# A change to a kernel

A Trainium2 kernel in raw Bass. Each change is traced through the code before it is run; then its result is given, and at the end why.

## The inputs

From the reference program:

~~~python
D_MODEL = 1024
BATCH = 1
SEQ = 2048
DEPTH = 1
DEC_BATCH = 8
DEC_SEQ = 8
PAST_LEN = 4096
PAGE_SIZE = 128
N_MIXERS = 4
W_GRP = D_MODEL // N_MIXERS
D_IN = 9 * W_GRP
LRU_HEADS = 4
LRU_HD = W_GRP // LRU_HEADS
LRU_CONV = 4
LRU_C = 8.0
SCONV_W = 3
S5_CH = 16
S5_GROUPS = W_GRP // S5_CH
S5_STATE = 64
ATT_HEADS = 4
HEAD_DIM = W_GRP // ATT_HEADS
PATTERNS = ((128, 1), (512, 4), (2048, 16))
MAX_WINDOW = 2048
Q_BLK = 128
REL_BUCKETS = 32
REL_MAX_DIST = 2048
N_GROUPS = 4
EXP_PER_GROUP = 8
N_EXPERTS = N_GROUPS * EXP_PER_GROUP
TOP_K = 2
D_EXPERT = 512
MOE_BLK = 128
EPS = 1e-6
NEG = -1e30
kernel_name = 'hybrid_parallel_groups_decode_step'
~~~

The reference program's inputs, by name, type and shape:

~~~text
x_prompt: float32 [1, 2048, 1024]
x_sample: float32 [8, 8, 1024]
c_prompt: float32 [1, 1024]
c_sample: float32 [8, 1024]
state_lru_h: float32 [1, 8, 256]
state_lru_conv: float32 [1, 8, 3, 256]
state_sconv: float32 [1, 8, 2, 256]
state_s5_re: float32 [1, 8, 16, 64]
state_s5_im: float32 [1, 8, 16, 64]
cache_win_k: float32 [1, 8, 2048, 4, 64]
cache_win_v: float32 [1, 8, 2048, 4, 64]
rel_bias: float32 [32, 4]
mod_w: float32 [1, 1024, 6144]
mod_b: float32 [1, 6144]
norm_mix: float32 [1, 1024]
norm_ffn: float32 [1, 1024]
w_in: float32 [1, 1024, 2304]
lru_conv_w: float32 [1, 4, 256]
lru_conv_b: float32 [1, 256]
lru_wa: float32 [1, 4, 64, 64]
lru_ba: float32 [1, 256]
lru_wx: float32 [1, 4, 64, 64]
lru_bx: float32 [1, 256]
lru_lambda: float32 [1, 256]
sconv_w: float32 [1, 3, 256]
s5_log_dt: float32 [1, 16]
s5_a_re: float32 [1, 16, 64]
s5_a_im: float32 [1, 16, 64]
s5_b_re: float32 [1, 16, 64, 16]
s5_b_im: float32 [1, 16, 64, 16]
s5_c_re: float32 [1, 16, 16, 64]
s5_c_im: float32 [1, 16, 16, 64]
s5_d: float32 [1, 256]
s5_glu_w: float32 [1, 256, 512]
s5_glu_b: float32 [1, 512]
q_norm: float32 [1, 64]
k_norm: float32 [1, 64]
out_norm: float32 [1, 1024]
w_out: float32 [1, 1024, 1024]
router_g_w: float32 [1, 1024, 4]
router_g_b: float32 [1, 4]
router_e_w: float32 [1, 1024, 32]
router_e_b: float32 [1, 32]
moe_w_gate: float32 [1, 32, 1024, 512]
moe_w_up: float32 [1, 32, 1024, 512]
moe_w_down: float32 [1, 32, 512, 1024]
~~~

## The kernel

This version passes the check below. Parts that the changes do not touch are left out, as marked.

~~~python
from contextlib import ExitStack
import numpy as np
import concourse.bass as bass
from concourse import mybir
F32 = mybir.dt.float32
I32 = mybir.dt.int32
ALU = mybir.AluOpType
ACT = mybir.ActivationFunctionType
AX = mybir.AxisListType
P = 128
D = 1024
KT = D // P
TP = 2048
NB, NS = 8, 8
T = TP + NB * NS
W = 256
NT = -(-T // P)
# ... lines 18 to 22 left out
NC = NCP + NB
GH = 8
# ... lines 25 to 44 left out
HB = 64
RUNB = T // 128 + 1
NBLK = 32 * RUNB + 1
LOW, HIGH = slice(0, HB), slice(HB, P)
# ... lines 49 to 66 left out
def ring_plan(schedule, tiles):
    base, n = {}, 0
    for step in schedule:
        base[step] = n
        n += tiles.get(step[0], 0)
    return base
def build(nc, A, O):
    with ExitStack() as ctx:
        sems = {}
        def S(name):
            name = AGAIN.get(name, name)
            if name not in sems:
                sems[name] = ctx.enter_context(nc.semaphore(name))
            return sems[name]
        def linker(eng, name):
            count = [0]
            def link(ins):
                count[0] += 1
                ins.then_inc(S(name), 1)
                eng.wait_ge(S(name), count[0])
            return link
        arena = ctx.enter_context(nc.sbuf_tensor("arena", [P, 53200], F32))
        top = [0]
        def take(n, at=None):
            if at is None:
                at = top[0]
                top[0] += n
            assert at + n <= 53200, (at, n)
            return arena[:, at:at + n]
        bank = [ctx.enter_context(nc.psum_tensor(f"bank{i}", [P, 512], F32)) for i in range(8)]
# ... lines 97 to 107 left out
        lg = take(NT * 36).rearrange("p (i n) -> p i n", i=NT)
        zero = lg.rearrange("p i n -> p (i n)")[:, 0:512]
        s5_at = top[0]
# ... lines 111 to 115 left out
        ff_at = top[0]
        ff = take(GH * 9 * 16).rearrange("p (g d c) -> p g d c", g=GH, d=9)
        toep = take(GH * P).rearrange("p (g m) -> p g m", g=GH)
        emat_at = top[0]
        emat = take(GH * P).rearrange("p (g m) -> p g m", g=GH)
        emat2 = take(GH * P).rearrange("p (g m) -> p g m", g=GH)
        hfin_at = top[0]
# ... lines 123 to 125 left out
        h_at = top[0]
        hT = take(KT * T).rearrange("p (k t) -> p k t", k=KT)
        w_at = top[0]
        wz = take(3 * 1024).rearrange("p (n k m) -> p n k m", n=3, k=KT)
        zst = take(2 * T).rearrange("p (n t) -> p n t", n=2)
        m_at = top[0]
        BW = 2144
        buf = [take(BW) for _ in range(9)]
        m_end = top[0]
# ... lines 135 to 137 left out
        v_at = top[0]
# ... lines 139 to 147 left out
        top[0] = s5_at + 3072
        grow = take(3072).rearrange("p (n d) -> p n d", n=3)
        ts = take(2056, s5_at + 3072)
        mw = take(48).rearrange("p (n h) -> p n h", n=12)
# ... lines 152 to 155 left out
        assert top[0] <= h_at
        top[0] = h_at
# ... lines 158 to 160 left out
        kc_at = top[0]
# ... lines 162 to 165 left out
        vc_at = top[0]
        xt = take(2 * 1024).rearrange("p (n d) -> p n d", n=2)
        x1 = take(2 * 1024).rearrange("p (n d) -> p n d", n=2)
        h2 = take(2 * 1024).rearrange("p (n d) -> p n d", n=2)
        h2T = take(2 * 1024).rearrange("p (n k t) -> p n k t", n=2, k=KT)
        vc = take(2 * 2560, vc_at).rearrange("p (n k c) -> p n k c", n=2, k=10)
        vn = take(512, vc_at + 5120).rearrange("p (b c) -> p b c", b=2)
# ... lines 173 to 178 stand in the diff
        nrow = take(1024)
        assert top[0] <= m_at
        top[0] = m_at
# ... lines 182 to 184 left out
        grow_s = take(3072, m_at).rearrange("p (n d) -> p n d", n=3)
# ... lines 186 to 189 left out
        assert top[0] <= 53200
# ... lines 191 to 193 left out
        top[0] = rt_at
        tri = take(P)
        io32 = take(32)
        oh1, oh2, em, tt, R = (take(P).rearrange("p (i e) -> p i e", i=4) for _ in range(5))
# ... lines 198 to 202 left out
        pay = take(NT * 8).bitcast(I32).rearrange("p (i k w) -> p i k w", i=NT, k=2)
        payf = take(NT * 8, top[0] - NT * 8).rearrange("p (i k w) -> p i k w", i=NT, k=2)
        slot = take(24).rearrange("p (n i k) -> p n i k", n=3, k=2)
        rowi = take(NT * 2).bitcast(I32).rearrange("p (i k) -> p i k", k=2)
# ... lines 207 to 210 left out
        assert top[0] <= kc_at
# ... lines 212 to 215 left out
        yb = take(2 * 1024, vc_at + 6144).rearrange("p (s d) -> p s d", s=2)
# ... lines 217 to 219 left out
        top[0] = s5_at
# ... lines 221 to 223 left out
        hh = take(512)
# ... lines 225 to 230 left out
        cur_at = top[0]
# ... lines 232 to 234 left out
        assert top[0] <= h_at
# ... lines 236 to 259 left out
        att_d = dram("att_d", (2, TP, 264))
# ... lines 261 to 266 left out
        def tile(i):
            return ([("qkv", i)] if i < NT else []) + ([("qkn", i - 1)] if 1 <= i <= NT else []) + ([("qkt", i - 2)] if i >= 2 else [])
        SCHEDULE = [("mod",), ("norm1",), *(("z", i, c) for c in range(3) for i in range(2)), ("modp", 0),
# ... lines 270 to 280 left out
        BLOCKS = []
        for c in range(4):
            for n in range(4 * c, 4 * c + 4):
                k0 = max(n - 1, 0)
                BLOCKS.append((0, c, slice(n * QB, (n + 1) * QB), slice(k0 * QB, (n + 1) * QB), range(k0, n + 1)))
            for r in range(4):
                BLOCKS.append((1, c, slice(r + 4 * QB * c, r + 4 * (QB * (c + 1) - 1) + 1, 4),
                               slice(r, r + 4 * (QB * (c + 1) - 1) + 1, 4), range(4 * r, 4 * r + c + 1)))
        NU = 4 * len(BLOCKS)
        def unit(u):
            pair = [("au", u), ("au", u + 1)] if u % 2 == 0 else []
            return [(f, n) for f, n in [("ao", u - 3), *pair, ("at", u - 1), ("ap", u - 2)] if 0 <= n < NU]
        VPART = ((0, 4), (4, 8), (8, 11))
        def sample(u):
            out = []
            if u in (28, 56):
                out.append(("so", u // 28 - 1))
            hf, n = divmod(u, 28)
            if hf < 2:
                for f, first in (("sS", 3), ("sV", 18)):
                    for p in range(2):
                        if 0 <= n - first - 6 * p < 3:
                            out.append((f, 2 * hf + p, n - first - 6 * p))
                if n == 13:
                    out += [("sB", hf), ("sE", hf)]
                if 15 <= n < 18:
                    out.append(("sT", hf, n - 15))
            return out
        def tiles(i, j):
            out = [[("pe", i - 1, 1), ("x", i - 1), ("m1", i + 1)],
# ... lines 311 to 314 left out
                   [("mo", i + 1)],
# ... lines 316 to 326 stand in the diff
                out.append(("pre",))
# ... lines 328 to 335 left out
        ROUTE.setdefault((NT + 1, 2), []).extend([("w1",)] + [(f, 4) for f in RSTEPS] + [("ut",)])
        FIRST_ROW = 48
        for u in range(FIRST_ROW + 8 * (NT + 4)):
            i, j = divmod(u - FIRST_ROW, 8)
            SCHEDULE += unit(u) + sample(u) + (tiles(i - 2, j) if i >= 0 else [])
        B7 = {s: n for n, s in enumerate(s for s in SCHEDULE if s[0] in ("mo", "t", "l", "rk"))}
        SCHEDULE += [("moe",)]
        def batch(b):
            return range(4 * b, min(4 * b + 4, NT))
        ZN = {s[1:]: n for n, s in enumerate(s for s in SCHEDULE if s[0] == "z")}
        TILES = {"A": 10, "s5prep": 4, "s5a": 4, "s5b": 5, "s5c": 8, "outA": 5, "outB": 5, "outC": 5, "glu": 10, "qkt": 1, "tab": 7}
        base = ring_plan(SCHEDULE, TILES)
# ... lines 348 to 367 left out
        def barrier(eng):
# ... lines 369 to 377 left out
                    eng.sem_inc(S("second_part"), 1)
# ... lines 379 to 384 stand in the diff
            for name, before, n in signals:
# ... lines 386 to 402 left out
        def _(sp):
# ... lines 404 to 469 left out
            def qkt(step, i):
                r, t0 = rows(i), i * P
# ... lines 472 to 475 left out
            def bar(step, n):
                if n == 1:
                    for q in range(3):
                        sp.wait_ge(S(f"st_k{q}"), 16 * len(range(q, NT, 3)))
                    sp.wait_ge(S("st_qkT"), 16 * NT)
# ... lines 481 to 505 left out
            def ldq(step, c):
# ... lines 507 to 509 left out
                sp.wait_ge(S("st_qkT"), 16 * min(4 * c + 4, NT))
# ... lines 511 to 517 left out
            def att_out(step, u):
                if u % 4 == 3:
# ... lines 520 to 523 left out
                    sp.dma_start(dst, ost[:, bk % 2]).then_inc(S(f"st_att{bk % 2}"), 16)
            def smp_out(step, hf):
# ... lines 526 to 537 stand in the diff
                    sp.wait_ge(S("st_smp"), 32)
                    for b in range(NB):
# ... lines 540 to 551 stand in the diff
                    sp.wait_ge(S("x1_ready"), i - 1)
                sp.dma_start(xt[0:r, i % 2], A["x"][t0:t0 + r]).then_inc(S(f"ld_xt{i % 2}"), 16)
            def sample_rows(out, c, done):
                rows_of = mod_d[1:9, c * D:(c + 1) * D]
# ... lines 556 to 567 stand in the diff
            def weights_of(e, free):
                s = e % 2
# ... lines 570 to 574 left out
            def pre(step):
                sp.wait_ge(S("att_s"), NU)
                sp.wait_ge(S("att_pv"), NU)
                weights_of(0, None)
            def stored(step):
# ... lines 580 to 584 left out
                sp.wait_ge(S("b7_free"), B7["l", NT - 1] + 1)
                weights_of(1, None)
                sp.dma_start(grow_s[0:64, 0], O["y"][TP:T]).then_inc(S("ld_fin"), 16)
                sample_rows(grow_s[0:64, 1], 5, "ld_fin")
# ... lines 589 to 595 left out
            run({"mod": mod, "modp": modp, "z": z, "wq": wq, "qkv": qkv, "qkt": qkt, "tabl": tabl, "tabs": tab, "ldq": ldq, "bar": bar,
                 "ao": att_out, "so": smp_out, "ma": row_att, "mx": row_in, "xt": row_x, "st": row_out, "grow": grows,
                 "pre": pre, "w1": stored, "moe": moe})
        @block.gpsimd
        def _(pool):
# ... lines 601 to 612 left out
            def load_xa(j):
                xa = ztile(XA, j)
                pool.dma_start(buf[5][:, 3:3 + TP], xa[:, 0:TP]).then_inc(S("ld_lru"), 16)
                pool.dma_start(buf[5][:, 3 + TP:3 + TP + 88].rearrange("p (b s) -> p b s", b=NB)[:, :, 3:11],
                               xa[:, TP:T].rearrange("p (b s) -> p b s", b=NB)).then_inc(S("ld_lru"), 16)
            def load_ga(j):
                pool.dma_start(buf[6][:, 0:T], ztile(GA, j)).then_inc(S("ld_ga"), 16)
            def gluo(step):
                pool.wait_ge(S("mx_full"), base["glu", 1] + 10)
                load_xa(0)
                load_ga(0)
            def conv(step, j):
                rows, st = slice(j * P, j * P + P), stage_a(j)
# ... lines 626 to 630 left out
                pool.dma_start(O["p_lru_conv"][rows], st[:, 9:12]).then_inc(S("st_mix"), 16)
                pool.dma_start(O["s_lru_conv"][rows], st[:, 12:36].rearrange("p (b s) -> p b s", b=NB)).then_inc(S("st_mix"), 16)
# ... lines 633 to 636 left out
            def scan(step, j):
                rows, st = slice(j * P, j * P + P), stage_a(j)
                pool.wait_ge(S("lru_h"), j + 1)
                pool.dma_start(O["p_lru_h"][rows], st[:, 0:1], allow_slow_non_contiguous=True).then_inc(S("st_mix"), 16)
                pool.dma_start(O["s_lru_h"][rows], st[:, 1:9]).then_inc(S("st_mix"), 16)
# ... lines 642 to 645 left out
            def sconv(step, j):
                rows, st = slice(j * P, j * P + P), stage_b(j)
# ... lines 648 to 650 left out
                pool.dma_start(O["p_sconv"][rows], st[:, 0:2]).then_inc(S("st_mix"), 16)
                pool.dma_start(O["s_sconv"][rows], st[:, 2:18].rearrange("p (b s) -> p b s", b=NB)).then_inc(S("st_mix"), 16)
# ... lines 653 to 655 left out
            def outA(step):
                pool.wait_ge(S("mx_full"), base["outA",] + 5)
# ... lines 658 to 674 left out
            def s5_out(step, j):
                pool.wait_ge(S("s5_y"), j + 1)
                pool.wait_ge(S("s5_fin"), j + 1)
                yb = buf[7 + j][:, 0:GH * NC].rearrange("p (g n) -> p g n", g=GH)
                yd = y5_d[j].rearrange("(g c) (s n) -> s c g n", c=SC, s=CL)
                for s in range(CL):
                    pool.dma_start(yd[s], yb[16 * s:16 * s + 16]).then_inc(S("st_y5"), 16)
# ... lines 682 to 701 left out
            def smp(step):
# ... lines 703 to 712 left out
                def values(b):
# ... lines 714 to 716 left out
                    pool.dma_start(vn[0:8, b % 2], O["v"][TP + 8 * b:TP + 8 * b + 8]).then_inc(S(f"ld_vc{b % 2}"), 16)
# ... lines 718 to 722 left out
                pool.dma_start(nrow, A["nffn"].broadcast_to([P, D])).then_inc(S("ld_rows"), 16)
# ... lines 724 to 727 left out
                for q, c in enumerate((2, 4, 3)):
                    pool.dma_start(grow[:, q], mod_d[0:1, c * D:(c + 1) * D].broadcast_to([P, D])).then_inc(S("ld_rows"), 16)
            def rinit(step):
                pool.wait_ge(S("att_pT"), NU)
                pool.wait_ge(S("att_pv"), NU)
                link(pool.memset(dflt, 0))
                link(pool.iota(dflt[:, :, 1], pattern=[[0, NBLK - 1]], base=T, channel_multiplier=1))
# ... lines 735 to 745 stand in the diff
                link(pool.affine_select(out=tri, in_=tri, compare_op=ALU.is_gt, fill=0.0, base=0, pattern=[[1, P]], channel_multiplier=-1))
                pool.sem_inc(S("route_const"), 1)
            def scatter(step, b):
                if b == 0:
                    pool.wait_ge(S("st_dflt"), 32)
# ... lines 751 to 757 stand in the diff
            def moe(step):
# ... lines 759 to 771 left out
                def add(n, s):
# ... lines 773 to 783 left out
                    pool.indirect_dma_start(out=O["y"], out_offset=bass.IndirectOffsetOnAxis(ap=sidx[:, s:s + 1], axis=0),
                                            in_=yb[:, s], in_offset=None, compute_op=ALU.add).then_inc(S("acc"), 16)
# ... lines 786 to 794 left out
                pool.wait_ge(S("st_tok"), 16 * 2 * NT)
# ... lines 796 to 812 left out
                pool.dma_start(grow_s[0:64, 2], O["y"][T + P:T + P + 64]).then_inc(S("ld_sums"), 16)
                pool.wait_ge(S("y_fin"), 1)
                pool.dma_start(O["y"][TP:T], grow_s[0:64, 2]).then_inc(S("st_fin"), 16)
# ... lines 816 to 819 left out
        def _(act):
# ... lines 821 to 825 left out
            def s5par(step):
# ... lines 827 to 831 left out
                link(act.activation(s5p[:, 13], s5p[:, 4], ACT.Exp, scale=float(CL)))
# ... lines 833 to 836 left out
            def norm1(step):
# ... lines 838 to 845 left out
                def rstd(*cs):
                    for c in cs:
                        t0, w = CHUNKS[c]
                        act.wait_ge(S("norm1_mm"), c + 1)
                        link(act.activation(rst1[:, t0:t0 + w], bank[SUMB[c]][:, 0:w], ACT.Ln, bias=eps_c, scale=1.0 / D))
                    t = slice(CHUNKS[cs[0]][0], CHUNKS[cs[-1]][0] + CHUNKS[cs[-1]][1])
                    link(act.activation(rst1[:, t], rst1[:, t], ACT.Exp, scale=-0.5))
                    act.sem_inc(S("norm1_rstd"), len(cs))
                def affine(c):
# ... lines 855 to 857 left out
                    for k in range(AFK):
                        link(act.activation(hT[:, k, t0:t0 + w], hT[:, k, t0:t0 + w], ACT.Identity,
                                            bias=modT[:, k, 0:1], scale=1.0))
# ... lines 861 to 918 left out
            def s5_out(step, j):
                for g in range(GH):
                    n = base[step] + g
# ... lines 922 to 930 left out
            def glu(step, h):
                for m in (2 * h, 2 * h + 1):
                    for c, (t0, w) in enumerate(CHUNKS):
                        n = base[step] + 5 * (m % 2) + c
# ... lines 935 to 945 left out
            def out(step):
                act.wait_ge(S("mixer_done"), done_before(step[0]))
                for c, (t0, w) in enumerate(CHUNKS):
                    n = base[step] + c
                    act.wait_ge(S("mx_full"), n + 1)
                    link(act.activation(buf[2][:, t0:t0 + w], mx(n)[:, 0:w], ACT.Ln, bias=eps_c, scale=1.0 / W))
                    act.sem_inc(S(f"mx_free{n % RB}"), 1)
                link(act.activation(buf[2][:, 0:T], buf[2][:, 0:T], ACT.Exp, scale=-0.5))
                act.sem_inc(S("out_rstd"), 1)
            def qkv(step, i):
                r, t0 = rows(i), i * P
# ... lines 957 to 966 left out
            def qkn(step, i):
                r = rows(i)
# ... lines 969 to 971 left out
            def qkt(step, i):
                r = rows(i)
                n = base[step]
# ... lines 975 to 985 left out
            def tab(step):
                for c in range(7):
                    w = min(512, L1 + L2 + L3 - 512 * c)
                    n = base[step] + c
# ... lines 990 to 999 left out
            def att_turned(step, u):
                if u % 2:
                    w = 128 * len(BLOCKS[u // 4][4])
                    act.wait_ge(S("att_pT"), u + 1)
                    if u >= 4:
                        act.wait_ge(S("att_pv"), u - 3)
# ... lines 1006 to 1011 left out
            def smp_turned(step, hf, q):
# ... lines 1013 to 1015 left out
                if q == 2:
# ... lines 1017 to 1033 stand in the diff
                for k in range(2):
                    link(act.activation(odt[:, i % 2, k, 0:r], bank[7][:, k * P:k * P + r], ACT.Copy, scale=V("out_norm", 6 + k)))
# ... lines 1036 to 1042 stand in the diff
                    act.wait_ge(S("b7_full"), B7["t", i - 2, 1] + 1)
# ... lines 1044 to 1061 stand in the diff
            def gate_exp(step, b):
# ... lines 1063 to 1076 left out
            def moe(step):
# ... lines 1078 to 1081 left out
                def silu(n):
# ... lines 1083 to 1089 left out
                    with act.Else():
                        ready()
                        act.activation(gs[LOW], bank[2][HIGH, :], ACT.Silu).then_inc(S("silu"), 1)
                def out(n, s):
# ... lines 1094 to 1097 left out
                    with act.If(entry(act, two, n) > 0):
                        ready()
                        act.copy(yb[:, s, 512:1024], bank[5][:, :]).then_inc(S("yA"), 1)
                    with act.Else():
                        ready()
                        act.copy(yb[LOW, s, 512:1024], bank[5][HIGH, :]).then_inc(S("yA"), 1)
                def scale(n, s):
# ... lines 1105 to 1107 left out
                    act.activation(fac, g2p, ACT.Identity, bias=curf[:, s, 1:2], scale=curf[:, s, 0:1]).then_inc(S("fac_ready"), 1)
                def body(it):
                    last = isinstance(it, int) and it == LAST
                    for s in range(2):
# ... lines 1112 to 1116 left out
                        scale(n, s)
# ... lines 1118 to 1129 left out
        def _(dve):
            link = linker(dve, "dve_own")
            TT, STT, TS = dve.tensor_tensor, dve.scalar_tensor_tensor, dve.tensor_scalar
            def bc(ap, w):
                return ap.unsqueeze(2).broadcast_to([ap.shape[0], ap.shape[1], w])
            def s5par(step):
# ... lines 1136 to 1142 left out
                def reduce_angle(dst, shift):
                    link(TS(dst, ang, shift, None, ALU.add))
                    link(TS(mag, dst, float(0.5 / np.pi), 12582912.0, ALU.mult, ALU.add))
                    link(TS(mag, mag, 12582912.0, None, ALU.subtract))
                    link(STT(dst, mag, -6.28125, dst, ALU.mult, ALU.add))
                    link(STT(dst, mag, float(-(2 * np.pi - 6.28125)), dst, ALU.mult, ALU.add))
# ... lines 1149 to 1445 left out
            def gluy(step):
                dve.wait_ge(S("ld_glu"), 16 * 5)
                for j in range(2):
                    y, u = buf[j][:, 0:T], buf[2 + j][:, 0:T]
                    link(STT(y, u, V("s5_d", j), y, ALU.mult, ALU.add))
# ... lines 1451 to 1458 left out
            def out(step):
                row = {"outAn": 0, "outBn": 2, "outCn": 4}[step[0]]
                dve.wait_ge(S("out_rstd"), OUTN[step[0][:-1]])
                for j in range(2):
                    o = buf[OUTS[step[0][3]][j]][:, 0:T]
                    link(STT(o, o, V("out_norm", row + j), buf[2][:, 0:T], ALU.mult, ALU.mult))
                dve.sem_inc(S("out_normed"), 1)
                dve.sem_inc(S("mixer_done"), 1)
            def qkv(step, i):
                r = rows(i)
# ... lines 1469 to 1476 left out
            def qkn(step, i):
                r = rows(i)
# ... lines 1479 to 1489 left out
            def att_max(step, u):
# ... lines 1491 to 1495 left out
                if u % 4 == 0 and u >= 8:
                    dve.wait_ge(S(f"st_att{(u // 4) % 2}"), 16 * (u // 8))
                if u >= 4:
                    dve.wait_ge(S("att_pT"), u - 3)
                dve.wait_ge(S("att_s"), u + 1)
                m = ost[:, (u // 4) % 2, u % 4, 64:65]
                link(dve.tensor_tensor_reduce(out=ssb[:, u % 4, 0:w], in0=bank[u % 2][:, 0:w], in1=tab[:, tab.shape[1] - w:],
                                              scale=1.0, scalar=-3e38, op0=ALU.add, op1=ALU.max, accum_out=m))
                link(TS(nmax[:, u % 4:u % 4 + 1], m, -1.0, None, ALU.mult))
                dve.sem_inc(S("att_max"), 1)
            def att_turned(step, u):
                if u % 2 == 0:
                    w = 128 * len(BLOCKS[u // 4][4])
                    dve.wait_ge(S("att_pT"), u + 1)
                    if u >= 4:
                        dve.wait_ge(S("att_pv"), u - 3)
                    link(dve.tensor_copy(pt[:, u % 4, 0:w], bank[2 + u % 2][:, 0:w]))
                    dve.sem_inc(S("att_ptV"), 1)
            def att_out(step, u):
                if u % 4 == 3:
                    bk = u // 4
                    dve.wait_ge(S("att_pv"), u + 1)
                    link(dve.tensor_copy(ost[:, bk % 2, :, 0:64], bank[4][:, 0:256].rearrange("p (h c) -> p h c", h=4)))
                    dve.sem_inc(S("att_o"), 1)
            def smp(step):
                dve.wait_ge(S("ld_q4"), 16)
                link(dve.memset(qb, 0.0))
                for hp in range(2):
                    for hx in range(2):
                        rr = slice(64 * hx, 64 * hx + 64)
                        link(dve.tensor_copy(qb[rr, :, hp, 8 * (2 * hp + hx):8 * (2 * hp + hx) + 8],
                                             qkT[rr, hp, TP:T].rearrange("p (b s) -> p b s", b=NB)))
# ... lines 1528 to 1543 left out
            def smp_out(step, hf):
# ... lines 1545 to 1549 left out
                    dve.wait_ge(S("st_smp"), 16)
                link(dve.tensor_reduce(so, sov.rearrange("p (h c) -> p c h", h=4), AX.X, ALU.add))
# ... lines 1552 to 1566 stand in the diff
                link(TT(d1, m[:, 0, :, 64], mm_, ALU.subtract))
# ... lines 1568 to 1581 stand in the diff
                    link(dve.reciprocal(den, den))
# ... lines 1583 to 1590 left out
                ss = mw[0:r, 9, 0:1]
                link(dve.tensor_tensor_reduce(out=osq[0:r], in0=o, in1=o, scale=1.0, scalar=0.0, op0=ALU.mult, op1=ALU.add, accum_out=ss))
# ... lines 1593 to 1599 stand in the diff
                link(dve.reciprocal(ss, ss))
# ... lines 1601 to 1633 stand in the diff
                link(dve.tensor_reduce(top_[:, 0:n], src, AX.X, ALU.max))
                link(TT(tmp, src, bc(top_[:, 0:n], w), ALU.is_equal))
                link(TT(tmp, tmp, iota, ALU.mult))
                link(dve.tensor_reduce(mn[:, 0:n], tmp, AX.X, ALU.min))
                link(TT(dst, iota, bc(mn[:, 0:n], w), ALU.is_equal))
            def route_group(step, b):
                n, i0 = len(batch(b)), 4 * b
                if b == 0:
                    dve.wait_ge(S("route_const"), 1)
                    link(dve.tensor_copy(io32, io_i[:, 0:32]))
                    link(dve.tensor_copy(nP, io_i[:, 32:33]))
                    link(TS(cbase, io32, 64.0, float(RUNB * P), ALU.add, ALU.mult))
# ... lines 1646 to 1653 stand in the diff
                first_max(o4, g, m1, x4, n, 4)
                link(TT(x4, g, bc(m1[:, 0:n], 4), ALU.subtract))
# ... lines 1656 to 1658 left out
            def route_first(step, b):
                n = len(batch(b))
                first_max(oh1[:, 0:n], em[:, 0:n], m1, tt[:, 0:n], n, 32)
                link(STT(em[:, 0:n], oh1[:, 0:n], -2e30, em[:, 0:n], ALU.mult, ALU.add))
            def route_second(step, b):
# ... lines 1664 to 1672 stand in the diff
                n, i0 = len(batch(b)), 4 * b
                dve.wait_ge(S("rt_e"), b + 1)
                g, p, x = gp[:, 0:n], p1[:, 0:n], dif[:, 0:n]
                link(dve.tensor_reduce(g, gx[:, 0:n], AX.X, ALU.add))
                link(dve.reciprocal(g, g))
# ... lines 1678 to 1686 stand in the diff
                dve.wait_ge(S("rt_mm"), b + 1)
                for i in range(n):
                    link(TT(R[:, i], rk[:, 0, i], cnt, ALU.add))
                    link(TT(cnt, cnt, rk[:, 1, i], ALU.add))
                for k, oh in enumerate((oh1, oh2)):
# ... lines 1692 to 1697 left out
                link(STT(p, c, -float(P), s, ALU.mult, ALU.add))
                link(STT(rowi[:, i0:i0 + n].rearrange("p i k -> p (i k)"), p, float(NBLK), c, ALU.mult, ALU.add))
                dve.sem_inc(S("dest_ready"), 1)
            def units(step):
# ... lines 1702 to 1710 left out
                link(STT(ohu, starts, nP, le, ALU.is_le, ALU.subtract))
# ... lines 1712 to 1716 left out
                link(STT(rem, b, -float(MOEB), cn, ALU.mult, ALU.add))
                link(STT(q8[:, 0:1], ex, float(RUNB), b, ALU.mult, ALU.add))
# ... lines 1719 to 1725 left out
                link(STT(q8[:, 3:4], fl, -2.0, exc, ALU.mult, ALU.add))
# ... lines 1727 to 1731 left out
                link(TS(fl[0:1], fl[0:1], 12582912.0, None, ALU.subtract))
# ... lines 1733 to 1743 stand in the diff
                    dve.tensor_copy(xgT[:, s, 0:4], bank[0][:, :].rearrange("p (k t) -> p k t", k=4)).then_inc(S("xtV"), 1)
                def hidden(n):
# ... lines 1746 to 1750 left out
                    with dve.If(entry(dve, two, n) > 0):
                        ready()
                        TT(hh, gs, bank[3][:, :], ALU.mult).then_inc(S("h_ready2"), 1)
                    with dve.Else():
                        ready()
                        TT(hh[LOW], gs[LOW], bank[3][LOW, :], ALU.mult).then_inc(S("h_ready2"), 1)
# ... lines 1757 to 1760 left out
                def out(n, s):
                    def scaled(rr):
# ... lines 1763 to 1766 left out
                        TT(yb[rr, s, 0:512], bank[4][rr, :], fac[rr, 0:512], ALU.mult).then_inc(S("yH"), 1)
                        dve.wait_ge(S("yA"), n + 1)
                        TT(yb[rr, s, 512:1024], yb[rr, s, 512:1024], fac[rr, 512:1024], ALU.mult).then_inc(S("yV"), 1)
# ... lines 1770 to 1789 left out
                link(TT(grow_s[0:64, 2], grow_s[0:64, 2], grow_s[0:64, 1], ALU.mult))
                link(TT(grow_s[0:64, 2], grow_s[0:64, 2], grow_s[0:64, 0], ALU.add))
                dve.sem_inc(S("y_fin"), 1)
            run({"modp": modp, "s5par": s5par, "norm1": norm1, "Ac": conv, "Ap": lru, "As": scan, "B": sconv, "s5tab": s5tab,
                 "s5prep": s5prep, "s5a": s5_in, "s5b": s5_turn, "gluy": gluy, "gluo": gluo, "outAn": out, "outBn": out, "outCn": out,
                 "qkv": qkv, "qkn": qkn, "bar": barrier(dve),
                 "au": att_max, "at": att_turned, "ao": att_out, "smp": smp, "sB": smp_max, "so": smp_out, "growv": grows,
# ... lines 1797 to 1799 left out
        def _(pe):
# ... lines 1801 to 1938 left out
            def qkv(step, i):
                r, t0 = rows(i), i * P
# ... lines 1941 to 1952 left out
            def qkt(step, i):
                r = rows(i)
                n = base[step]
# ... lines 1956 to 1960 left out
            def tab(step):
                pe.wait_ge(S("ld_tab"), 32)
                for c in range(7):
                    w = min(512, L1 + L2 + L3 - 512 * c)
                    n = base[step] + c
                    mx_take(pe, n)
                    mm(mx(n)[0:4, 0:w], rbx[0:33], tabc[0:33, 512 * c:512 * c + w], start=True, stop=True).then_inc(S("mx_full"), 1)
            def att_scores(step, u):
# ... lines 1969 to 1975 left out
                mm(bank[u % 2][:, 0:128 * len(vt)], qkT[rr, h // 2, q], qkT[rr, 2 + h // 2, k], start=True, stop=True).then_inc(S("att_s"), 1)
# ... lines 1977 to 1984 left out
            def att_pv(step, u):
# ... lines 1986 to 1991 left out
                for c, t in enumerate(vt):
                    ins = mm(bank[4][:, 64 * h:64 * h + 64], pt[:, u % 4, c * P:(c + 1) * P], v[:, t, 64 * h:64 * h + 64],
                             start=(c == 0), stop=(c == len(vt) - 1))
                ins.then_inc(S("att_pv"), 1)
            def smp_scores(step, pair, c):
# ... lines 1997 to 2002 left out
                if hf and p == 0:
                    pe.wait_ge(S("smp_pt"), 3)
                    if c == 2:
                        pe.wait_ge(S("smp_o"), 1)
# ... lines 2007 to 2011 left out
                if c == 2:
                    for hp in range(2):
                        for b, rr in two:
                            ins = mm(bank[7][rr, 256:264], qb[:, b, hp, :], qkT[:, 2 + hp, TP + 8 * b:TP + 8 * b + 8],
# ... lines 2016 to 2025 left out
            def smp_pv(step, pair, part):
# ... lines 2027 to 2032 left out
                for c in range(*VPART[part]):
                    for b, rr in two:
                        if c < 10:
                            mm(bank[7][rr, 0:256], spt[:, c, rr], vc[:, b % 2, c, :], start=(c == 0), stop=False, tile_position=(0, rr.start))
                        else:
# ... lines 2038 to 2044 stand in the diff
                else:
                    pe.wait_ge(S("smp_o"), 2)
                for k in range(2):
# ... lines 2048 to 2054 stand in the diff
                    if i:
                        pe.wait_ge(S("prj_free"), 2 * i - 1 + q)
# ... lines 2057 to 2062 left out
                    ins = mm(bank[5 + q][0:r], l, wo[:, k, 512 * q:512 * q + 512], start=(k == 0), stop=(k == KT - 1))
# ... lines 2064 to 2070 stand in the diff
                    kk = 4 * q + k
# ... lines 2072 to 2078 stand in the diff
                    mm(bank[7][0:r, 0:36], h2T[:, i % 2, k, 0:r], rw[:, k, :], start=(k == 0), stop=False)
# ... lines 2080 to 2088 left out
            def units(step):
                pe.wait_ge(S("ut_ready"), 1)
                pe.wait_ge(S("prj_free"), 2 * NT)
                pe.transpose(bank[6][0:8, 0:P], q8, ident).then_inc(S("ut_mm"), 1)
            def moe(step):
# ... lines 2094 to 2106 left out
                def choose(f, n, s, names):
                    own, t, w = entry(pe, used, n), entry(pe, two, n), entry(pe, par, n)
                    with pe.If(own > 0):
# ... lines 2110 to 2121 left out
                def up(n, s, w, full):
# ... lines 2123 to 2135 left out
                    for k in range(KT):
                        gate = mm(bank[2][HIGH, :], xgT[:, s, k, LOW], wg[w][:, k, :], start=(k == 0), stop=(k == KT - 1), tile_position=(0, HB))
                        rise = mm(bank[3][LOW, :], xgT[:, s, k, LOW], wu[w][:, k, :], start=(k == 0), stop=(k == KT - 1), tile_position=(0, 0))
                    gate.then_inc(S("g_mm"), 1)
                    rise.then_inc(S("u_mm"), 1)
                def hturn(n):
                    hq = hh.rearrange("p (q k) -> p k q", k=4)
# ... lines 2143 to 2148 left out
                def down(n, s, w, full):
# ... lines 2150 to 2159 left out
                    else:
                        for k in range(4):
                            mm(bank[4][LOW, :], hhT[:, k, LOW], wd[w][:, k, 0:512], start=(k == 0), stop=(k == 3), tile_position=(0, 0))
                            ins = mm(bank[5][HIGH, :], hhT[:, k, LOW], wd[w][:, k, 512:1024], start=(k == 0), stop=(k == 3), tile_position=(0, HB))
# ... lines 2164 to 2198 left out
        add = np.where(n > 0, np.log(np.maximum(n, 1)), NEG)
        out.append(np.concatenate([oh, add[None]], axis=0))
# ... lines 2201 to 2286 left out
~~~

## The check

Each version is built for the chip and then run in the instruction-level simulator with its race detector on. The run must end, and the outputs must be finite and agree with the reference within bounds. A version can fail by a data race, a semaphore race, a deadlock, NaN or inf, wrong values, a read of memory that it has not written, or a refusal by the build. The simulator fills memory that was never written with NaN and refuses most reads of bytes that still belong to an earlier tile.

## Change 1, to the kernel above

~~~diff
--- before.py
+++ after.py
@@ -173,6 +173,7 @@
         spp = take(1288, vc_at + 5632)
         sov = take(256, vc_at + 6920)
         spt = take(11 * P).rearrange("p (n m) -> p n m", n=11)
+        shift_s = take(1024, top[0] - 11 * P)
         rw = take(288).rearrange("p (k n) -> p k n", k=KT)
         rb = take(36)
         osq = take(256)
@@ -316,11 +317,13 @@
                    [("t", i - 1, 0)],
                    [("t", i - 1, 1)]][j]
             out = [("p", i, j // 4, j % 4)] + out
-            if (i, j) in ((-1, 4), (9, 0)):
-                out.append(("grow", int(i > 0)))
-            out = [s for s in out if s[0] == "grow" or 0 <= s[1] < NT]
-            if (i, j) in ((-1, 4), (10, 2)):
-                out.append(("growv", int(i > 0)))
+            out = [s for s in out if 0 <= s[1] < NT]
+            if (i, j) == (-1, 4):
+                out.append(("growv", 0))
+            if (i, j) == (-1, 5):
+                out.append(("grow", 1))
+            if (i, j) == (0, 0):
+                out.append(("growv", 1))
             if (i, j) == (7, 0):
                 out.append(("rinit",))
             if (i, j) == (9, 5):
@@ -379,6 +382,13 @@
             return f
         def rows(i):
             return min(P, T - i * P)
+        OWN = 1
+        def row_at(i):
+            return TP if i == OWN else P * (i - (i > OWN))
+        def merged(i):
+            return i + 1 - (i > OWN)
+        def row_count(i):
+            return T - TP if i == OWN else P
         def entry(eng, row, n, lo=0, hi=1):
             return eng.value_load(row[0:1, bass.ds(n, 1)], min_val=lo, max_val=hi)
         def skipped(eng, signals):
@@ -526,12 +536,12 @@
                 sp.wait_ge(S("smp_o"), hf + 1)
                 sp.dma_start(smp_d[4 * hf:4 * hf + 4].rearrange("b h s c -> (b h s) c"), so).then_inc(S("st_smp"), 16)
             def row_att(step, i):
-                t0 = i * P
+                t0 = row_at(i)
                 if i >= 2:
                     sp.wait_ge(S("mrg_o"), i - 1)
-                if i < NT - 1:
+                if i != OWN:
                     for q in range(2):
-                        sp.wait_ge(S(f"st_att{q}"), 64 * (i // 4 + 1))
+                        sp.wait_ge(S(f"st_att{q}"), 64 * (t0 // 512 + 1))
                     sp.dma_start(ma[:, i % 2].rearrange("p q h c -> p q (h c)"),
                                  att_d[:, t0:t0 + P].rearrange("q t c -> t q c")).then_inc(S(f"ld_ma{i % 2}"), 16)
                 else:
@@ -540,12 +550,12 @@
                         sp.dma_start(od[8 * b:8 * b + 8, i % 2].rearrange("p (h c) -> p h c", h=4),
                                      smp_d[b].rearrange("h s c -> s h c")).then_inc(S("ld_od"), 16)
             def row_in(step, i):
-                r, t0 = rows(i), i * P
+                r, t0 = row_count(i), row_at(i)
                 if i >= 2:
                     sp.wait_ge(S("prj_mm"), 2 * (i - 1))
                 sp.dma_start(mixl[:, i % 2, :, 0:r], mix_d[:, :, t0:t0 + r].rearrange("k p t -> p k t")).then_inc(S(f"ld_mix{i % 2}"), 16)
             def row_x(step, i):
-                r, t0 = rows(i), i * P
+                r, t0 = row_count(i), row_at(i)
                 if i < 2:
                     sp.wait_ge(S("smp_o"), 2)
                 else:
@@ -556,12 +566,11 @@
                 sp.dma_start(out, rows_of.unsqueeze(1).broadcast_to([NB, NS, D])).then_inc(S(done), 16)
             def grows(step, own):
                 if own:
-                    sp.wait_ge(S("att_s"), NU)
-                    sp.wait_ge(S("att_pv"), NU)
-                    for q, c in enumerate((2, 4, 3)):
-                        sample_rows(grow_s[0:64, q], c, "ld_rows_s")
+                    sp.wait_ge(S("smp_o"), 2)
+                    for rows_to, c in ((x1[0:64, OWN], 2), (h2[0:64, OWN], 4), (shift_s[0:64], 3)):
+                        sample_rows(rows_to, c, "ld_rows_s")
             def row_out(step, i):
-                r, t0 = rows(i), i * P
+                r, t0 = row_count(i), row_at(i)
                 sp.wait_ge(S("h2_ready"), i + 1)
                 sp.dma_start(O["y"][t0:t0 + r], x1[0:r, i % 2]).then_inc(S(f"st_x1{i % 2}"), 16)
                 sp.dma_start(h2_d[t0:t0 + r], h2[0:r, i % 2]).then_inc(S(f"st_h2{i % 2}"), 16)
@@ -735,11 +744,12 @@
                 pool.dma_start(tok_v[:, 0:NBLK - 1, :], dflt).then_inc(S("st_dflt"), 16)
                 pool.dma_start(tok_v[:, NBLK - 1:NBLK, :], dflt[:, 0:1, :]).then_inc(S("st_dflt"), 16)
                 link(pool.memset(pay, 0))
-                for w in range(2):
-                    for k in range(2):
-                        link(pool.iota(pay[:, :, k, w], pattern=[[P, NT]], base=0, channel_multiplier=1))
                 for k in range(2):
-                    link(pool.iota(pay[:, NT - 1:NT, k, 1], pattern=[[0, 1]], base=T + P, channel_multiplier=1))
+                    for w in range(2):
+                        link(pool.iota(pay[:, 0:1, k, w], pattern=[[0, 1]], base=0, channel_multiplier=1))
+                        link(pool.iota(pay[:, 2:NT, k, w], pattern=[[P, NT - 2]], base=P, channel_multiplier=1))
+                    link(pool.iota(pay[:, OWN:OWN + 1, k, 0], pattern=[[0, 1]], base=TP, channel_multiplier=1))
+                    link(pool.iota(pay[:, OWN:OWN + 1, k, 1], pattern=[[0, 1]], base=T + P, channel_multiplier=1))
                 link(pool.iota(io_i[:, 0:32], pattern=[[1, 32]], base=-64, channel_multiplier=0))
                 link(pool.iota(io_i[:, 32:33], pattern=[[0, 1]], base=0, channel_multiplier=1))
                 link(pool.memset(tri, 1.0))
@@ -751,7 +761,7 @@
                 pool.wait_ge(S("pay_ready"), b + 1)
                 pool.wait_ge(S("dest_ready"), b + 1)
                 for i in batch(b):
-                    r = rows(i)
+                    r = row_count(i)
                     for k in range(2):
                         pool.indirect_dma_start(out=tok_d, out_offset=bass.IndirectOffsetOnAxis(ap=rowi[0:r, i, k:k + 1], axis=0),
                                                 in_=pay[0:r, i, k], in_offset=None).then_inc(S("st_tok"), 16)
@@ -1017,17 +1027,17 @@
                     link(act.copy(spt[0:8, 10], bank[7][0:8, 2 * P:3 * P]))
                 act.sem_inc(S("smp_pt"), 1)
             def mrg_exp(step, i):
-                if i < NT - 1:
-                    act.wait_ge(S("mrg_d"), i + 1)
+                if i != OWN:
+                    act.wait_ge(S("mrg_d"), merged(i))
                     link(act.activation(mw[:, 4:6], mw[:, 2:4], ACT.Exp))
                     act.sem_inc(S("mrg_e"), 1)
             def mrg_sqrt(step, i):
-                r = rows(i)
+                r = row_count(i)
                 act.wait_ge(S("mrg_ss"), i + 1)
                 link(act.activation(mw[0:r, 9, 0:1], mw[0:r, 9, 0:1], ACT.Sqrt))
                 act.sem_inc(S("mrg_sqrt"), 1)
             def mrg_turned(step, i):
-                r = rows(i)
+                r = row_count(i)
                 act.wait_ge(S("b7_full"), B7[step] + 1)
                 if i >= 2:
                     act.wait_ge(S("prj_mm"), 2 * (i - 1))
@@ -1036,7 +1046,7 @@
                 act.sem_inc(S("b7_free"), 1)
                 act.sem_inc(S("odT_ready"), 1)
             def x1_squares(step, i):
-                r = rows(i)
+                r = row_count(i)
                 act.wait_ge(S("x1_ready"), i + 1)
                 if i >= 2:
                     act.wait_ge(S(f"st_h2{i % 2}"), 16 * (i // 2))
@@ -1044,18 +1054,18 @@
                 link(act.activation(h2[0:r, i % 2], x1[0:r, i % 2], ACT.Square, accum_out=mw[0:r, 10, 0:1]))
                 act.sem_inc(S("x1_ss"), 1)
             def x1_sqrt(step, i):
-                r = rows(i)
+                r = row_count(i)
                 act.wait_ge(S("x1_var"), i + 1)
                 link(act.activation(mw[0:r, 10, 0:1], mw[0:r, 10, 0:1], ACT.Sqrt))
                 act.sem_inc(S("x1_sqrt"), 1)
             def h2_turned(step, i, q):
-                r = rows(i)
+                r = row_count(i)
                 act.wait_ge(S("b7_full"), B7[step] + 1)
                 link(act.copy(h2T[:, i % 2, 4 * q:4 * q + 4, 0:r], bank[7][:, :].rearrange("p (k t) -> p k t", k=4)[:, :, 0:r]))
                 act.sem_inc(S("b7_free"), 1)
                 act.sem_inc(S("h2T_ready"), 1)
             def logits(step, i):
-                r = rows(i)
+                r = row_count(i)
                 act.wait_ge(S("b7_full"), B7[step] + 1)
                 link(act.copy(lg[0:r, i], bank[7][0:r, 0:36]))
                 act.sem_inc(S("b7_free"), 1)
@@ -1552,15 +1562,16 @@
                 link(TS(so, so, sst[:, 3:4], None, ALU.mult))
                 dve.sem_inc(S("smp_o"), 1)
             def grows(step, own):
-                g, r = (grow_s, 64) if own else (grow, P)
-                dve.wait_ge(S("ld_rows"), 16 * 4)
                 if own:
                     dve.wait_ge(S("ld_rows_s"), 16 * 3)
-                link(STT(g[0:r, 1], g[0:r, 1], 1.0, nrow[0:r], ALU.add, ALU.mult))
+                    link(STT(nrow[0:64], h2[0:64, OWN], 1.0, nrow[0:64], ALU.add, ALU.mult))
+                else:
+                    dve.wait_ge(S("ld_rows"), 16 * 4)
+                    link(STT(grow[:, 1], grow[:, 1], 1.0, nrow, ALU.add, ALU.mult))
             def mrg_max(step, i):
-                if i == NT - 1:
+                if i == OWN:
                     return
-                dve.wait_ge(S(f"ld_ma{i % 2}"), 16 * (i // 2 + 1))
+                dve.wait_ge(S(f"ld_ma{i % 2}"), 16 * (i // 2 + (i % 2 == 0)))
                 m = ma[:, i % 2]
                 mm_, d1, d2 = (mw[:, n] for n in (1, 2, 3))
                 link(TT(mm_, m[:, 0, :, 64], m[:, 1, :, 64], ALU.max))
@@ -1568,14 +1579,14 @@
                 link(TT(d2, m[:, 1, :, 64], mm_, ALU.subtract))
                 dve.sem_inc(S("mrg_d"), 1)
             def mrg_sum(step, i):
-                r = rows(i)
+                r = row_count(i)
                 o = od[0:r, i % 2]
                 if i >= 2:
                     dve.wait_ge(S("b7_full"), B7["mo", i - 2] + 1)
-                if i < NT - 1:
+                if i != OWN:
                     m = ma[:, i % 2]
                     e1, e2, den, w1, w2 = (mw[:, n] for n in (4, 5, 6, 7, 8))
-                    dve.wait_ge(S("mrg_e"), i + 1)
+                    dve.wait_ge(S("mrg_e"), merged(i))
                     link(TT(w1, e1, m[:, 0, :, 65], ALU.mult))
                     link(TT(w2, e2, m[:, 1, :, 65], ALU.mult))
                     link(TT(den, w1, w2, ALU.add))
@@ -1593,7 +1604,7 @@
                 link(TS(ss, ss, 1.0 / W, EPS, ALU.mult, ALU.add))
                 dve.sem_inc(S("mrg_ss"), 1)
             def mrg_norm(step, i):
-                r = rows(i)
+                r = row_count(i)
                 o = od[0:r, i % 2]
                 ss = mw[0:r, 9, 0:1]
                 dve.wait_ge(S("mrg_sqrt"), i + 1)
@@ -1601,33 +1612,33 @@
                 link(TS(o, o, ss, None, ALU.mult))
                 dve.sem_inc(S("mrg_o"), 1)
             def prj_gate(step, i, q):
-                r = rows(i)
-                g = grow_s if i == NT - 1 else grow
+                r = row_count(i)
                 if q == 0 and i >= 2:
                     dve.wait_ge(S(f"st_x1{i % 2}"), 16 * (i // 2))
                 c = slice(512 * q, 512 * q + 512)
                 dve.wait_ge(S("prj_mm"), 2 * i + q + 1)
-                link(TT(x1[0:r, i % 2, c], bank[5 + q][0:r], g[0:r, 0, c], ALU.mult))
+                gate = x1[0:r, i % 2, c] if i == OWN else grow[:, 0, c]
+                link(TT(x1[0:r, i % 2, c], bank[5 + q][0:r], gate, ALU.mult))
                 dve.sem_inc(S("prj_free"), 1)
             def x1_sum(step, i):
-                r = rows(i)
+                r = row_count(i)
                 dve.wait_ge(S(f"ld_xt{i % 2}"), 16 * (i // 2 + 1))
                 link(TT(x1[0:r, i % 2], x1[0:r, i % 2], xt[0:r, i % 2], ALU.add))
                 dve.sem_inc(S("x1_ready"), 1)
             def x1_var(step, i):
-                ss = mw[0:rows(i), 10, 0:1]
+                ss = mw[0:row_count(i), 10, 0:1]
                 dve.wait_ge(S("x1_ss"), i + 1)
                 link(TS(ss, ss, 1.0 / D, EPS, ALU.mult, ALU.add))
                 dve.sem_inc(S("x1_var"), 1)
             def x1_norm(step, i):
-                r = rows(i)
-                g = grow_s if i == NT - 1 else grow
+                r = row_count(i)
+                scale, shift = (nrow[0:r], shift_s[0:r]) if i == OWN else (grow[:, 1], grow[:, 2])
                 ss = mw[0:r, 10, 0:1]
                 dve.wait_ge(S("x1_sqrt"), i + 1)
                 link(dve.reciprocal(ss, ss))
                 h = h2[0:r, i % 2]
-                link(STT(h, x1[0:r, i % 2], ss, g[0:r, 1], ALU.mult, ALU.mult))
-                link(TT(h, h, g[0:r, 2], ALU.add))
+                link(STT(h, x1[0:r, i % 2], ss, scale, ALU.mult, ALU.mult))
+                link(TT(h, h, shift, ALU.add))
                 dve.sem_inc(S("h2_ready"), 1)
             def first_max(dst, src, top_, tmp, n, w):
                 iota = io32[:, 0:w].unsqueeze(1).broadcast_to([P, n, w])
@@ -1646,8 +1657,8 @@
                     link(dve.tensor_copy(cnt, cbase))
                     link(dve.memset(q8, 0.0))
                     link(dve.memset(ones32, 1.0))
-                if b == 4:
-                    link(dve.memset(lg[64:128, NT - 1], 0.0))
+                if b == 0:
+                    link(dve.memset(lg[64:128, OWN], 0.0))
                 dve.wait_ge(S("b7_free"), B7["l", batch(b)[-1]] + 1)
                 g, e = lg[:, i0:i0 + n, 0:4], lg[:, i0:i0 + n, 4:36]
                 o4, x4, p4, E = one4[:, 0:n], gx[:, 0:n], pen[:, 0:n], em[:, 0:n]
@@ -1664,9 +1675,9 @@
                 n = len(batch(b))
                 first_max(oh2[:, 0:n], em[:, 0:n], m2, tt[:, 0:n], n, 32)
                 link(TT(dif[:, 0:n], m2[:, 0:n], m1[:, 0:n], ALU.subtract))
-                if b == 4:
-                    link(dve.memset(oh1[64:128, 0:1], 0.0))
-                    link(dve.memset(oh2[64:128, 0:1], 0.0))
+                if b == 0:
+                    link(dve.memset(oh1[64:128, OWN:OWN + 1], 0.0))
+                    link(dve.memset(oh2[64:128, OWN:OWN + 1], 0.0))
                 link(TT(em[:, 0:n], oh1[:, 0:n], oh2[:, 0:n], ALU.add))
                 dve.sem_inc(S("rt_oh"), 1)
             def route_gates(step, b):
@@ -1678,9 +1689,9 @@
                 link(TS(p, x, 1.0, None, ALU.add))
                 link(dve.reciprocal(p, p))
                 link(TT(p, p, g, ALU.mult))
-                w = 3 if b == 4 else 2
-                link(dve.tensor_copy(payf[:, i0:i0 + n, 0, w], p))
-                link(TT(payf[:, i0:i0 + n, 1, w], p, x, ALU.mult))
+                for a, z, w in ((0, 1, 2), (1, 2, 3), (2, 4, 2)) if b == 0 else ((0, n, 2),):
+                    link(dve.tensor_copy(payf[:, i0 + a:i0 + z, 0, w], p[:, a:z]))
+                    link(TT(payf[:, i0 + a:i0 + z, 1, w], p[:, a:z], x[:, a:z], ALU.mult))
                 dve.sem_inc(S("pay_ready"), 1)
             def route_slots(step, b):
                 n, i0 = len(batch(b)), 4 * b
@@ -1733,11 +1744,11 @@
                 link(TS(nadd, fl[0:1], 32.0, None, ALU.mult))
                 link(TS(fl[0:1], fl[0:1], float(LAST), None, ALU.min))
                 link(TS(ngat, fl[0:1], 16.0, 32.0, ALU.mult, ALU.add))
-                link(dve.memset(hh[HIGH], 0.0))
-                link(dve.memset(yb[HIGH], 0.0))
                 dve.wait_ge(S("ut_mm"), 1)
                 link(dve.tensor_copy(tabi[0:8], bank[6][0:8, 0:P]))
                 dve.sem_inc(S("route_done"), 1)
+                link(dve.memset(hh[HIGH], 0.0))
+                link(dve.memset(yb[HIGH], 0.0))
             def moe(step):
                 def xt_half(n, s):
                     dve.wait_ge(S("xT_mm"), n * 2 + 1)
@@ -2038,7 +2049,7 @@
                             mm(bank[7][rr, 0:256], spt[0:8, 10, rr], vn[0:8, b % 2], start=False, stop=True,
                                tile_position=(0, rr.start)).then_inc(S("smp_pv"), 1)
             def mrg_turn(step, i):
-                r = rows(i)
+                r = row_count(i)
                 pe.wait_ge(S("mrg_o"), i + 1)
                 if B7[step]:
                     pe.wait_ge(S("b7_free"), B7[step])
@@ -2048,7 +2059,7 @@
                     ins = pe.transpose(bank[7][:, k * P:k * P + r], od[0:r, i % 2, k * P:(k + 1) * P], ident[0:r, 0:r])
                 ins.then_inc(S("b7_full"), 1)
             def prj(step, i, q, part):
-                r = rows(i)
+                r = row_count(i)
                 if part == 0:
                     if q == 0:
                         pe.wait_ge(S(f"ld_mix{i % 2}"), 16 * (i // 2 + 1))
@@ -2064,7 +2075,7 @@
                 if part == 3:
                     ins.then_inc(S("prj_mm"), 1)
             def h2_turn(step, i, q):
-                r = rows(i)
+                r = row_count(i)
                 pe.wait_ge(S("h2_ready"), i + 1)
                 pe.wait_ge(S("b7_free"), B7[step])
                 for k in range(4):
@@ -2072,7 +2083,7 @@
                     ins = pe.transpose(bank[7][:, k * P:k * P + r], h2[0:r, i % 2, kk * P:(kk + 1) * P], ident[0:r, 0:r])
                 ins.then_inc(S("b7_full"), 1)
             def logits(step, i):
-                r = rows(i)
+                r = row_count(i)
                 pe.wait_ge(S("b7_free"), B7[step])
                 pe.wait_ge(S("h2T_ready"), 2 * i + 2)
                 for k in range(KT):
~~~

### Trace

1. The diff in order.
- `shift_s`: 1024 words at the base of `spt`.
- Schedule: `("grow", 0)` goes, `("grow", 1)` moves from (9,0) to (-1,5), and `growv` 1 moves from (10,2) to (0,0).
- New helpers `OWN`, `row_at`, `merged`, `row_count`: the 64 sample rows become tile 1.
- SP: `row_att`, `row_in`, `row_x`, `row_out` use the new row map. `grows` loads into `x1[0:64,1]`, `h2[0:64,1]`, `shift_s` after `smp_o` 2.
- Pool: `pay` iotas and scatter row counts.
- ACT: `mrg_d` counts and row counts.
- DVE: `grows`, merge waits, gate and scale sources, memsets of `lg`/`oh1`/`oh2`, gate columns, and two memsets moved behind `route_done`.
- PE: row counts.

2. Row map. T = 2112 and NT = 17. Tile 0 has t0 = 0, tile 1 has 2048 with 64 rows, tile 2 has 128, tile 9 has 1024, tile 16 has 1920. Each row is covered once, and tile 16 has 128 rows, ending at 2048.

3. Space of `shift_s`. `take(1024, top[0] - 11 * P)` follows the `spt` take, so it starts at `spt`'s base and uses 1024 of 1408 words. `top` does not move, and `rw` stays beyond it.

4. Are the three new destinations free after `smp_o` 2? From `vc_at`: xt 0..2048, x1 2048..4096, h2 4096..6144, h2T 6144..8192. So `x1[:,1]` is 3072..4096, inside `vc` slot 1 (2560..5120). `h2[:,1]` is 5120..6144, over `vn` (5120..5632) and part of `spp` (5632..6920). `spt` feeds `smp_pv`. The second `smp_o` increment ends DVE's `smp_out`, which consumes the result of the last value products. Those products read the last `vc`, `vn` and `spt`, and `spt` came from `spp`. All old readers are finished, so `sp.wait_ge(S("smp_o"), 2)` covers them.

5. Can SP block itself? Tiles run as `tiles(i - 2, j)` from u = 48, so (-1,5) is u = 61 and (0,0) is u = 64. `("so", 1)` is at u = 56, ahead of `grow` 1. For `row_att(1)`, SP waits `st_smp` 32, and SP itself issues that store at u = 56. The smallest tile index is -2, and every tile including 0 must be emitted, so `ma` can carry at most i+2; then `ma` 1 falls at (-1, j), u ≥ 56. At u = 56, `unit(u) + sample(u)` come before the tiles. No cycle, even with lines 311 to 314 left out.

6. Does removing `("grow", 0)` remove a load? SP's `grows` does nothing for own = 0. Pool issues `nrow` and the three `grow` rows, four DMAs on `ld_rows`; whether they sit in `smp` or under another step name is in lines 718 to 722, left out. The printed lines show only SP's registration of "grow". This remains an unseen place, with no printed fault.

7. Use of the loaded rows. `growv` 0 at (-1,4) waits `ld_rows` 64 and reads unmodified `nrow`. `growv` 1 at (0,0) waits `ld_rows_s` 48, three DMAs of 16, then overwrites `nrow[0:64]`. Both are linked on DVE, so the prompt scale is finished first. `prj_gate(1, q)` belongs to tile i = 1, after (0,0), and reads each half of `x1[0:64,1]` as it overwrites it elementwise. Half q = 1 is untouched by q = 0.
The old h2 contents are replaced by ACT's `x1_squares(1)`, which waits `x1_ready` 2; DVE increments that after `growv` 1 read h2. `shift_s` is read in `x1_norm(1)`, covered by the same 48. The TT has one PSUM input and one SBUF input, legal by the Trainium skill's page on PSUM.

8. Merge semaphores. DMA increments on `ld_ma0`: tiles 0, 2, ..., 16. The wait for 16 is 16*(8+1) = 144, nine loads. On `ld_ma1`: tiles 3, 5, ..., 15. Tile 3 waits 16*1, tile 15 waits 16*7 = 112, seven loads. `merged`: 0→1, 2→2, 16→16; DVE increments `mrg_d` 16 times. `mrg_e` agrees.
Could ACT overwrite `mw[4:6]` for tile 2 while DVE reads tile 0's? ACT waits `mrg_d` 2, incremented on DVE by `mrg_max(2)`, behind the linked `mrg_sum(0)`.
Slot reuse: `row_att(3)` waits `mrg_o` 2, and tile 1 puts nothing in slot 1 of `ma`.

9. Attention stores. `64 * (t0 // 512 + 1)`: each c has eight blocks, four per parity, 64 per semaphore. Tile 4 (t0 = 384) waits 64, tile 5 (512) waits 128, tile 16 (1920) waits 256. These are exact, and come no earlier in need than before.

10. Partial tile in slot 1. `od`, `h2T`, `odt`, `x1`, `h2` are read only on 0:64 rows or columns for tile 1: the transposes use `0:r`, logits writes `lg[0:64,1]`. DVE zeroes `lg[64:128, OWN]` at b = 0, disjoint in partitions from ACT's copy, so routing reads written bytes. `zero` overlaps these columns, but it is the same stretch tile 0's logits already use. The one-hots at index 1 are zeroed before their sum, so 64 padding rows count nothing.

11. Payload. `pay[:,0:1]` base 0; `pay[:,2:NT]` has 15 entries from 128 step 128, last 1920; OWN has w = 0 at 2048 and w = 1 at T+P = 2240, the values old tile 16 had. Gates in batch 0: tile 0 column 2, tile 1 column 3, tiles 2 and 3 column 2. Batch 4 has n = 1, column 2. `pool.memset(pay, 0)` supplies the unused column. Scatter uses 64 rows for tile 1. The final read `O["y"][T + P:T + P + 64]` matches.

12. Moved memsets. `route_done` now rises before `hh[HIGH]` and `yb[HIGH]` are zeroed. Could ACT write full `yb` first? Its `out` copies `bank[5]`, filled by `down`, which needs the transposed `hh`, which needs DVE's `hidden`. DVE runs `hidden` after both linked memsets. Pool's add waits for the scaled result. `yb` covers h2T, whose last PE readers precede `b7_free` for the last logits, waited in routing. The delayed writes have no early competitor in the printed lines.

13. `stored` reads `O["y"][TP:T]`, now written by tile 1 through slot 1 instead of slot 0. Its store waits are in lines 580 to 584, left out; nothing printed shows slot 1 omitted. `grow_s` at `m_at` is now used only there and in the `moe` steps, and its two loads there are still issued.

14. Weighing: no printed line gives a certain fault. The riskiest new access is the early DMA into `x1[0:64,1]`, `h2[0:64,1]` and `shift_s`, closed before by `smp_o` 2 and after by `ld_rows_s` 48. Residual doubt lies in Pool's step for the prompt rows and SP's store waits. The forecast is a pass.

Verdict before the run: it passes the check (chance of passing: 80 in 100).

### Result

The version passed the check. It also gave the right result on a Trainium2 chip.

## Why change 1 passed

A near version deadlocked:

~~~text
DeadlockException: Deadlock detected!
simulate(): machine quiescent with 34 timeline(s) still parked — deadlock:
  core 0 I-12913: parked on SemWait { wait: SyncWait { sync_type: semaphore, id: 154, ant_name: Some("glu_gelu"), wait_mode: sem_ge_imm, wait_value: Some(18), wait_reg: None }, receive_overhead_ns: 29 }
  core 0 I-1367: parked on SemWait { wait: SyncWait { sync_type: semaphore, id: 155, ant_name: Some("glu_y"), wait_mode: sem_ge_imm, wait_value: Some(128), wait_reg: None }, receive_overhead_ns: 8 }
[cut]
~~~

From that version to this one:

~~~diff
--- before.py
+++ after.py
@@ -386,4 +386,6 @@
         def row_at(i):
             return TP if i == OWN else P * (i - (i > OWN))
+        def merged(i):
+            return i + 1 - (i > OWN)
         def row_count(i):
             return T - TP if i == OWN else P
@@ -1027,5 +1029,5 @@
             def mrg_exp(step, i):
                 if i != OWN:
-                    act.wait_ge(S("mrg_d"), i + 1)
+                    act.wait_ge(S("mrg_d"), merged(i))
                     link(act.activation(mw[:, 4:6], mw[:, 2:4], ACT.Exp))
                     act.sem_inc(S("mrg_e"), 1)
@@ -1570,5 +1572,5 @@
                 if i == OWN:
                     return
-                dve.wait_ge(S(f"ld_ma{i % 2}"), 16 * (i // 2 + 1))
+                dve.wait_ge(S(f"ld_ma{i % 2}"), 16 * (i // 2 + (i % 2 == 0)))
                 m = ma[:, i % 2]
                 mm_, d1, d2 = (mw[:, n] for n in (1, 2, 3))
@@ -1585,5 +1587,5 @@
                     m = ma[:, i % 2]
                     e1, e2, den, w1, w2 = (mw[:, n] for n in (4, 5, 6, 7, 8))
-                    dve.wait_ge(S("mrg_e"), i + 1)
+                    dve.wait_ge(S("mrg_e"), merged(i))
                     link(TT(w1, e1, m[:, 0, :, 65], ALU.mult))
                     link(TT(w2, e2, m[:, 1, :, 65], ALU.mult))
~~~

The place most open to failure is the merge count, because tile 1 (`OWN = 1`) takes part in neither `ld_ma` nor `mrg_d`. `row_att(1)` loads `od` instead, and `mrg_max(1)` returns early.

In the near version `mrg_max(3)` waits for `ld_ma1` at 16*(3//2+1) = 32. Only tile 3 could have loaded into slot 1 by then, giving 16. The next load there, tile 5, waits for `mrg_o` 4, which needs tile 3 merged. That cycle holds whatever the left-out schedule lines say. `mrg_d` stops at 2 (tiles 0 and 2), while `mrg_exp(2)` waits for 3, so tile 2 is not merged either.

The passing version has `16 * (i // 2 + (i % 2 == 0))`, which gives 16 for tile 3. `merged(i)` gives 2 for tile 2, on `mrg_d` and on `mrg_e`.

The message reports 34 parked timelines. The two it shows wait on `glu_gelu` 18 and `glu_y` 128. `S` renames semaphores through `AGAIN`, whose contents are not printed, so these are likely reused names, and which waits they stand for cannot be pinned down. The tie rests on the four differing places.

The deciding rule comes from the code: a wait's threshold must cover the increment it stands for, and must not exceed the increments that can come before it.

The trace in hindsight. Step 8 decided it. Its counts hold: nine `ld_ma0` loads make 144, seven `ld_ma1` loads make 112, and `mrg_d` rises 16 times with `merged(16)` = 16. It tests the changed thresholds that the near version lacked.

Step 5 guessed the place of `ma` 1 in the left-out schedule. Step 6 rested on the left-out placement of the four `ld_rows` loads, and step 13 on the left-out store waits of `stored`. The pass settles those doubts for this version in the simulator, and the reported right result supports it on the chip. Step 14 named the early DMA as the riskiest access, while the near version broke on the merge counts of step 8.

To carry over. When a tile that skips a producer moves from the end of a sequence to the middle, recount every semaphore threshold that later tiles derive from their index, per buffer parity too.
